# A change to a kernel

A Trainium2 kernel in raw Bass. Each change is traced through the code before it is run; then its result is given, and at the end why.

## The inputs

From the reference program:

~~~python
D_MODEL = 2048
BATCH = 1
SEQ = 256
DEPTH = 1
CHUNK = 64
EPS = 1e-6
MIX_WIDTH = D_MODEL
RET_HEAD_DIM = 128
RET_WIDTH = MIX_WIDTH // 2
RET_HEADS = RET_WIDTH // RET_HEAD_DIM
ROPE_BASE = 10000.0
SWA_HEAD_DIM = 64
SWA_WIDTH = MIX_WIDTH - RET_WIDTH
SWA_HEADS = SWA_WIDTH // SWA_HEAD_DIM
SWA_GQA_RATIO = 8
SWA_KV_HEADS = SWA_HEADS // SWA_GQA_RATIO
SWA_WINDOW = 128
WINDOW_CHUNKS = SWA_WINDOW // CHUNK
RET_COLS = 4 * RET_WIDTH
SWA_Q_COLS = SWA_HEADS * SWA_HEAD_DIM
SWA_KV_COLS = SWA_KV_HEADS * SWA_HEAD_DIM
SWA_COLS = SWA_Q_COLS + 2 * SWA_KV_COLS
IN_COLS = RET_COLS + SWA_COLS
D_FF = ((8 * D_MODEL // 3 + 255) // 256) * 256
CONV_WIDTH = 3
NEG_INF = -1e30
kernel_name = "hybrid_retention_swa_sink_convglu"
_drawn_inputs = setup_inputs
def setup_inputs(seed: int = 0) -> dict:
    key = jax.random.key(seed)
    ks = jax.random.split(key, 13)
    f32 = jnp.float32
    nrm = lambda k, shape: jax.random.normal(k, shape, f32)
    return {
        "x": nrm(ks[0], (BATCH, SEQ, D_MODEL)),
        "ln1": 1.0 + 0.02 * nrm(ks[1], (DEPTH, D_MODEL)),
        "w_in": nrm(ks[2], (DEPTH, D_MODEL, IN_COLS)) * D_MODEL ** -0.5,
        "b_swa": 0.02 * nrm(ks[3], (DEPTH, SWA_COLS)),
        "ret_gn": 1.0 + 0.02 * nrm(ks[4], (DEPTH, RET_WIDTH)),
        "sinks": nrm(ks[5], (DEPTH, SWA_HEADS)),
        "w_out": nrm(ks[6], (DEPTH, MIX_WIDTH, D_MODEL)) * MIX_WIDTH ** -0.5,
        "ln2": 1.0 + 0.02 * nrm(ks[7], (DEPTH, D_MODEL)),
        "w_ffn_in": nrm(ks[8], (DEPTH, D_MODEL, 2 * D_FF)) * D_MODEL ** -0.5,
        "conv_w": nrm(ks[9], (DEPTH, CONV_WIDTH, D_FF)) * CONV_WIDTH ** -0.5,
        "conv_b": 0.02 * nrm(ks[10], (DEPTH, D_FF)),
        "w_ffn_out": nrm(ks[11], (DEPTH, D_FF, D_MODEL)) * D_FF ** -0.5,
        "ln_f": 1.0 + 0.02 * nrm(ks[12], (D_MODEL,)),
    }
def setup_inputs(seed=0):
    import zlib
    import numpy as np
    out = dict(_drawn_inputs(seed))
    spreads = {}
    factors = {'ln1': 2.961,
     'b_swa': 12.85,
     'ret_gn': 6.66,
     'sinks': 64.0,
     'ln2': 10.507,
     'conv_b': 14.99,
     'ln_f': 8.467}
    for name, (base, spread) in spreads.items():
        noise = np.random.default_rng([zlib.crc32(name.encode()), seed]).standard_normal(out[name].shape)
        drawn = base * np.exp(spread * noise) if base else spread * noise
        out[name] = __import__('jax').numpy.asarray(drawn.astype(out[name].dtype))
    for name, factor in factors.items():
        out[name] = (out[name] * factor).astype(out[name].dtype)
    return out
~~~

## The kernel

This version passes the check below. Parts that the changes do not touch are left out, as marked.

~~~python
from contextlib import ExitStack
import numpy as np
import concourse.bass as bass
from concourse import mybir
F32 = mybir.dt.float32
F32R = mybir.dt.float32r
BF16 = mybir.dt.bfloat16
I32 = mybir.dt.int32
ALU = mybir.AluOpType
ACT = mybir.ActivationFunctionType
AX_X = mybir.AxisListType.X
P = 128
D_MODEL = 2048
SEQ = 256
TOK = SEQ // P
KT = D_MODEL // P
COLS = 512
EPS = 1e-6
# ... lines 19 to 31 left out
GROUPS = D_FF // COLS
FT = COLS // P
BLOCKS = D_MODEL // COLS
# ... lines 35 to 46 left out
FFN_TILE = OUT_TILE + 8 * BLOCKS
GROUP_TILES = 16
DOWN_TILE = FFN_TILE + GROUP_TILES * GROUPS
FFT = D_FF // P
TILES = DOWN_TILE + 2 * FFT
PAIR_RING = 3
DOWN_PAIRS = FFT // 2
LAST_PAIR = 2 * DOWN_PAIRS - 1
S_PAIRS = list(range(3, 18, 2))
# ... lines 56 to 62 stand in the diff
C_GN = C_LN2 + KT
C_QB = C_GN + RET_HEADS
C_CB = C_QB + PAIRS
C_W01 = C_CB + D_FF // P
C_W2 = C_W01 + 2 * (D_FF // P)
N_COLS = C_W2 + D_FF // P
COL_SETS = [(C_LN1, C_LN2), (C_LN2, C_W01), (C_W01, C_W2), (C_W2, N_COLS)]
# ... lines 70 to 76 stand in the diff
TURN_AFTER = {17: 0, 19: 1, 26: 2}
def is_seven(pair):
    return pair % DOWN_PAIRS in S_SLOT
def sevens_before(pair):
    return sum(is_seven(p) for p in range(pair))
def is_head_tile(n):
    return HEAD_TILE <= n < OUT_TILE
def landed_value(n):
    return 16 * sum(2 if is_head_tile(m) else 1 for m in range(n % RAW, n + 1, RAW))
def build(nc, x, ln1, w_in, b_swa, ret_gn, sinks, w_out, ln2, w_ffn_in, conv_w, conv_b, w_ffn_out,
          ln_f, ident_in, rope_in, mask_in, decay_in, y):
    x_v = x.rearrange("b (t p) d -> (b p) t d", p=P)
    y_v = y.rearrange("b (t p) d -> (b p) t d", p=P)
# ... lines 90 to 92 left out
    w_ffn_in_v = w_ffn_in.rearrange("l (t p) n -> (l p) t n", p=P)
    w_ffn_out_v = w_ffn_out.rearrange("l (t p) n -> (l p) t n", p=P)
    b_swa_row = b_swa.rearrange("l n -> (l n)")
    with ExitStack() as ctx:
        def sb(name, shape, dt=F32, scope=ctx):
            return scope.enter_context(nc.sbuf_tensor(name, shape, dt))
        def sem(name):
            return ctx.enter_context(nc.semaphore(name))
# ... lines 101 to 111 stand in the diff
        w_lo = sb("w_lo", [P, SPLIT, 2 * COLS], F32R)
        part1 = ctx.enter_context(ExitStack())
        def s1(name, shape, dt=F32):
            return sb(name, shape, dt, part1)
        h_both = s1("h_both", [P, KT, 2, SEQ], F32R)
        h_hi, h_lo = h_both[:, :, 0, :], h_both[:, :, 1, :]
        mix_hi = s1("mix_hi", [P, KT, SEQ], F32R)
        mix_lo = s1("mix_lo", [P, KT, SEQ], F32R)
# ... lines 120 to 159 left out
        w_hi_third = sb("w_hi_third", [P, 2, 2 * COLS], F32R)
# ... lines 161 to 163 left out
        last_squares = sb("last_squares", [P, 2, SEQ])
        under_h = sb("under_h", [P, COLS])
        over_g = ctx.enter_context(ExitStack())
        y_tok = sb("y_tok", [P, TOK, D_MODEL], scope=over_g)
        lnf_row = sb("lnf_row", [P, D_MODEL], scope=over_g)
# ... lines 169 to 174 left out
        u_sum = sb("u_sum", [P, COLS], scope=over_sums)
# ... lines 176 to 182 left out
        def pair_hi(r):
            return (w_hi[:, 0:2, :], w_hi[:, 2:4, :], w_hi_third[:])[r % PAIR_RING]
        def pair_lo(r):
            return (w_lo[:, 0:2, :], w_lo[:, 2:4, :], w_lo_third[:])[r % PAIR_RING]
# ... lines 187 to 189 left out
        def part_hi(r):
            return (g_hi[:, 0], g_hi[:, 1], g_hi_third[:])[r % PAIR_RING]
        def part_lo(r):
            return (g_lo[:, 0], g_lo[:, 1], g_lo_third[:])[r % PAIR_RING]
# ... lines 194 to 198 left out
        acc0, acc1, bank_s, bank_tr = (ctx.enter_context(nc.psum_tensor(name, [P, 2, COLS], F32))
# ... lines 200 to 203 left out
        a_banks, b_banks = (acc0, bank_s), (acc1, bank_tr)
# ... lines 205 to 207 left out
        tile_used = sem("tile_used")
# ... lines 209 to 212 left out
        x_landed = [sem(f"x_landed{c}") for c in range(BLOCKS)]
# ... lines 214 to 229 left out
        sumsq_ready = sem("sumsq_ready")
# ... lines 231 to 284 left out
        sq_sum_ready = sem("sq_sum_ready")
        rest_ready = sem("rest_ready")
# ... lines 287 to 295 left out
        g_ready = sem("g_ready")
        g_hi_ready = sem("g_hi_ready")
        g_lo_ready = sem("g_lo_ready")
        g_sums_ready = sem("g_sums_ready")
        t_sum_ready = sem("t_sum_ready")
        t_hi_ready = sem("t_hi_ready")
        t_lo_ready = sem("t_lo_ready")
        u_ready = sem("u_ready")
# ... lines 304 to 309 stand in the diff
        y_stored = sem("y_stored")
        block = ctx.enter_context(nc.Block())
        @block.sync
        def _(sp):
            def free_raw(n):
                if not isinstance(n, int) or n >= RAW:
                    sp.wait_ge(lo_ready, n - RAW + 1)
            def load(n, slot, source):
# ... lines 318 to 328 left out
            def load_q(n):
                b, k = divmod(n - Q_TILE, 8)
# ... lines 331 to 339 left out
            def load_down_static(m):
                n = DOWN_TILE + m - RAW
                if n >= DOWN_TILE and is_seven((n - DOWN_TILE) // 2):
                    sp.wait_ge(t_sum_ready, 4 * sevens_before((n - DOWN_TILE) // 2 + 1))
                load_down(DOWN_TILE + m, (DOWN_TILE + m) % RAW, m % FFT, m // FFT)
            def load_half(half, x_sem, kv_sem):
                own, w = slice(half * SEQ, (half + 1) * SEQ), slice(half * COLS, (half + 1) * COLS)
                sp.dma_start(x_res[:, :, own], x_v[:, :, own]).then_inc(x_sem, 16)
# ... lines 348 to 351 left out
            for c in range(1, BLOCKS):
                own = slice(c * COLS, (c + 1) * COLS)
                sp.dma_start(x_res[:, :, own], x_v[:, :, own]).then_inc(x_landed[c], 16)
# ... lines 355 to 377 left out
                    load_up(f * GROUP_TILES + (n + k), (n + k) % RAW, k, f * COLS + COLS)
                for k in range(8):
                    load_up(f * GROUP_TILES + (n + 8 + k), (n + 8 + k) % RAW, k, f * COLS + (COLS + D_FF))
            for m in range(16):
                load_down_static(m)
            for m in range(16, 2 * FFT):
                load_down_static(m)
                if m == 2 * (DOWN_PAIRS + 14) + 1:
# ... lines 386 to 392 stand in the diff
        @block.tensor
        def _(pe):
            mm, turn = nc.tensor.matmul, nc.tensor.transpose
            def three_pass(out, lhs_hi, lhs_lo, rhs_hi, rhs_lo, first, last):
                mm(out, lhs_hi, rhs_hi, start=first, stop=False, skip_group_check=True)
                mm(out, lhs_hi, rhs_lo, start=False, stop=False, skip_group_check=True)
                return mm(out, lhs_lo, rhs_hi, start=False, stop=last, skip_group_check=True)
            def half_tile(t, slot, banks, act_hi, act_lo, row_blocks, first, last):
                width = 2 * COLS // len(row_blocks)
                for q, kt in enumerate(row_blocks):
                    own, w = slice(t * P, (t + 1) * P), slice(q * width, (q + 1) * width)
                    ins = three_pass(banks[t][:, 0:width], act_hi[:, kt, own], act_lo[:, kt, own],
# ... lines 405 to 407 left out
            def tile(n, slot, banks, act_hi, act_lo, row_blocks, first, last):
                pe.wait_ge(lo_ready, n + 1)
                half_tile(0, slot, banks, act_hi, act_lo, row_blocks, first, last)
                half_tile(1, slot, banks, act_hi, act_lo, row_blocks, first, last).then_inc(tile_used, 1)
            def x_turn(g, before):
                if g >= 4:
                    pe.wait_ge(h_lo_ready, before + g - 3)
                for q in range(2):
                    for t in range(TOK):
                        c = (2 * g + q) * P
                        ins = turn(turn_banks[g % 4][:, (2 * q + t) * P:(2 * q + t + 1) * P],
                                   x_res[:, t, c:c + P], ident[:])
                ins.then_inc(h_turned, 1)
            def cols_turn(i, bank):
                c0, c1 = COL_SETS[i]
                return turn(bank[:, c0:c1], rows[0:c1 - c0, i, :], ident[0:c1 - c0, 0:c1 - c0])
# ... lines 424 to 426 left out
            def kv_half(m, half):
# ... lines 428 to 432 left out
                for t in range(TOK):
                    own = slice(t * P, (t + 1) * P)
                    for q in (2 * half, 2 * half + 1):
                        kt, w = 4 * m + q, slice(q * KV_COLS, (q + 1) * KV_COLS)
                        ins = three_pass(acc[1][t][:, 0:KV_COLS], h_hi[:, kt, own], h_lo[:, kt, own],
                                         w_hi[:, m, w], w_lo[:, m, w], kt == 0, kt == KT - 1)
                if half == 1:
                    ins.then_inc(tile_used, 1)
# ... lines 441 to 467 left out
            def up_tile(n, slot, banks, k):
# ... lines 469 to 488 left out
                ins.then_inc(tile_used, 1)
# ... lines 490 to 616 left out
            def down_part(r, half, t, c, banks, first, last):
                own, block = slice(c * COLS, (c + 1) * COLS), 2 * half + t
                return three_pass(banks[c][:, t, :], part_hi(r)[:, block, :], part_lo(r)[:, block, :],
                                  pair_hi(r)[:, half, own], pair_lo(r)[:, half, own], first, last)
            def eight_products(r, banks, first=False, last=False):
                pe.wait_ge(g_lo_ready, r + 1)
                for half in range(2):
                    pe.wait_ge(lo_ready, DOWN_TILE + 2 * r + (half + 1 if r < 2 else 2))
                    for t in range(TOK):
                        for c in range(2):
                            ins = down_part(r, half, t, c, banks, first and half == 0, last and half == 1)
                    ins.then_inc(tile_used, 1)
            def seven_products(r, banks, others, first, last):
                hi_g, lo_g, hi_b, lo_b = part_hi(r), part_lo(r), pair_hi(r), pair_lo(r)
                left, right = slice(0, COLS), slice(COLS, 2 * COLS)
                def product(out, block, rhs_hi, rhs_lo, starts, stops):
                    return three_pass(out, hi_g[:, block, :], lo_g[:, block, :], rhs_hi, rhs_lo, starts, stops)
                pe.wait_ge(g_lo_ready, r + 1)
                pe.wait_ge(lo_ready, DOWN_TILE + 2 * r + 2)
                product(others[0][:, 0, :], 0, hi_b[:, 0, left], lo_b[:, 0, left], first, last)
                product(banks[0][:, 0, :], 2, hi_b[:, 1, left], lo_b[:, 1, left], False, False)
                product(banks[1][:, 0, :], 6, hi_b[:, 1, right], lo_b[:, 1, right], False, False)
                product(others[0][:, 1, :], 1, hi_b[:, 0, right], lo_b[:, 0, right], first, last)
                pe.wait_ge(t_lo_ready, sevens_before(r) + 1)
                product(others[1][:, 1, :], 5, t_hi[:, 0, :], t_lo[:, 0, :], first, last)
                product(others[1][:, 0, :], 4, t_hi[:, 1, :], t_lo[:, 1, :], first, last)
                product(banks[0][:, 1, :], 3, t_hi[:, 2, :], t_lo[:, 2, :], False, False).then_inc(tile_used, 2)
            def down_pair(r, banks, others):
                p = r % DOWN_PAIRS
                if is_seven(r):
                    seven_products(r, banks, others, p == S_PAIRS[0], p == S_PAIRS[-1])
                else:
                    eight_products(r, banks, p == 0, p == DOWN_PAIRS - 1)
            for k in range(8):
                pe.wait_ge(h_lo_ready, KT // 2 + max(k + 1, 6))
                up_tile(FFN_TILE + k, (FFN_TILE + k) % SPLIT, a_banks, k)
# ... lines 653 to 661 left out
            for k in range(8):
                up_tile(FFN_TILE + 8 + k, (FFN_TILE + 8 + k) % SPLIT, b_banks, k)
            with pe.Fori(0, GROUPS - 1) as f:
                n = FFN_TILE + GROUP_TILES
                up_group(f + 1, f * GROUP_TILES + n, n % SPLIT)
            pe.wait_ge(a_sum_ready, GROUPS * 2)
            for r in range(DOWN_PAIRS):
                if r == S_PAIRS[0]:
# ... lines 670 to 689 stand in the diff
            run = nc.scalar.activation
            def hi(n, turn=0, tiles=0, landings=0):
                if n >= TILES:
                    return
                act.wait_ge(raw_landed[n % RAW], turn * landings + landed_value(n))
                if n >= SPLIT:
                    act.wait_ge(tile_used, turn * tiles + (n - SPLIT + 1))
                run(w_hi[:, n % SPLIT, :], raw[:, n % RAW, :], ACT.Copy).then_inc(hi_ready, 1)
            def hi_half(m, half):
# ... lines 699 to 702 left out
                own = slice(half * COLS, (half + 1) * COLS)
                run(w_hi[:, m, own], raw[:, m, own], ACT.Copy).then_inc((half_hi_ready, hi_ready)[half], 1)
            def turned_hi(g, column, count):
                act.wait_ge(h_turned, count)
                for q in range(2):
                    kt = 2 * g + q
                    ins = run(h_hi[:, kt, :], turn_banks[g % 4][:, q * SEQ:(q + 1) * SEQ], ACT.Copy,
                              scale=cols[:, column + kt:column + kt + 1])
                ins.then_inc(h_hi_ready, 1)
            def to_sbuf(parity, last_tile, ready):
                act.wait_ge(tile_used, last_tile + 1)
                for t in range(TOK):
                    run(proj[:, parity, t, :, :], acc[parity][t][:].rearrange("p (g n) -> p g n", g=4),
                        ACT.Copy, scale=rstd[:, t:t + 1]).then_inc(ready, 1)
# ... lines 717 to 719 left out
            run(gate_t[:, 0, 0:1], ret_p[:, 0:1], ACT.Copy)
# ... lines 721 to 727 left out
            for t in range(TOK):
                hi(SPLIT + 1 + t)
                if t:
                    act.wait_ge(sumsq_ready, t)
                run(x_squares, x_res[:, t, :], ACT.Square, accum_out=sumsq[:, t, 0:1]).then_inc(sumsq_ready, 1)
            for n in range(SPLIT + 1 + TOK, Q_TILE + 12):
                hi(n)
            def q_copy(b):
                act.wait_ge(tile_used, Q_TILE + 8 * (b + 1))
# ... lines 737 to 749 left out
            def tanh_gate(s, j):
                act.wait_ge(head_in_sbuf, s * TOK + TOK)
                run(gate_t[:], proj[:, j, :, 3, :], ACT.Tanh, scale=0.5).then_inc(gate_t_ready, 1)
            def exp_scores(s):
                act.wait_ge(sink_in_ready, s + 1)
                for c in range(4):
                    b, a = divmod(c, 2)
                    keys = slice(b * WINDOW, (b + 1) * WINDOW)
                    run(probs[:, a, keys], probs[:, a, keys], ACT.Exp, bias=neg_max[:, c:c + 1],
                        accum_out=p_sum[:, c:c + 1]).then_inc(probs_ready, 1)
                run(sink_e[:], sink_in[:], ACT.Exp).then_inc(probs_ready, 1)
# ... lines 761 to 767 left out
            def qk_out(s):
                act.wait_ge(qk_turned, s + 1)
                run(qk_t[:], bank_t[:].rearrange("p (w n) -> p w n", w=2), ACT.Copy).then_inc(qk_t_ready, 1)
            def probs_out(s):
                act.wait_ge(probs_turned, s + 1)
                run(p_t[:], bank_s0[:].rearrange("p (a b n) -> p a b n", a=2, b=2), ACT.Copy).then_inc(p_t_ready, 1)
# ... lines 774 to 804 left out
            def square_sum(b, t, added, count, before):
                act.wait_ge(added, count)
                act.wait_ge(sumsq_ready, before)
                run(squares, x_res[:, t, b * COLS:(b + 1) * COLS].rearrange("p (a n) -> p a n", a=2),
                    ACT.Square, accum_out=sumsq[:, t, b:b + 1]).then_inc(sumsq_ready, 1)
            def last_square_sum(c, t, i):
                act.wait_ge(ffn_added, i + 1)
                act.wait_ge(sumsq_ready, TOK + TOK * BLOCKS + i)
                run(last_squares[:], x_res[:, t, c * COLS:(c + 1) * COLS].rearrange("p (a n) -> p a n", a=2),
                    ACT.Square, accum_out=sumsq[:, t, c:c + 1]).then_inc(sumsq_ready, 1)
# ... lines 815 to 825 left out
            def half_copy(banks, group, half, ready):
# ... lines 827 to 829 left out
                run(sums[:, own, :], banks[half][:, :, SEQ:2 * SEQ], ACT.Copy).then_inc(ready, 1)
# ... lines 831 to 842 left out
            def g_round(r):
                if r >= PAIR_RING:
                    act.wait_ge(tile_used, DOWN_TILE + 2 * (r - PAIR_RING + 1))
# ... lines 846 to 851 left out
            def hi_pair(r):
                for n in (DOWN_TILE + 2 * r, DOWN_TILE + 2 * r + 1):
                    act.wait_ge(raw_landed[n % RAW], landed_value(n))
                act.wait_ge(tile_used, DOWN_TILE + 2 * max(0, r - PAIR_RING + 1))
# ... lines 856 to 858 left out
                run(pair_hi(r), pair_raw(r), ACT.Copy).then_inc(hi_ready, 2)
                if is_seven(r):
                    if k:
                        before = max(p for p in range(r) if is_seven(p))
                        act.wait_ge(tile_used, DOWN_TILE + 2 * (before + 1))
                    act.wait_ge(t_sum_ready, 4 * k + 4)
                    run(t_hi[:], t_sum[:], ACT.Copy).then_inc(t_hi_ready, 1)
            def b_copies(group, tiles_before):
                act.wait_ge(tile_used, tiles_before)
                for half in range(2):
                    half_copy(b_banks, group, half, b_copied)
            def up_group(group, n, turn, last=False):
                for k in range(GROUP_TILES):
                    if k == 0:
                        b_copies(group - 1, turn * GROUP_TILES + n)
                    if k == 8:
                        act.wait_ge(tile_used, turn * GROUP_TILES + (n + 8))
                        for half in range(2):
                            half_copy(a_banks, group, half, a_copied)
# ... lines 878 to 888 left out
            act.wait_ge(tile_used, FFN_TILE + 8)
            for half in range(2):
                half_copy(a_banks, 0, half, a_copied)
# ... lines 892 to 900 left out
            b_copies(GROUPS - 1, DOWN_TILE)
            for r in range(2, LAST_PAIR + 1):
                g_round(r)
                hi_pair(r)
                if r in X_OUT_AT:
                    sweep = r // DOWN_PAIRS
                    others = (b_banks, a_banks)[sweep]
                    act.wait_ge(tile_used, DOWN_TILE + 2 * (sweep * DOWN_PAIRS + S_PAIRS[-1] + 1))
                    run(u_sum[:], others[0][:, 0, :], ACT.Copy).then_inc(u_ready, 1)
                if r == DOWN_PAIRS + 2:
                    for t in range(2 * TOK):
# ... lines 912 to 929 stand in the diff
            def lo(n, turn=0, tiles=0):
                if n >= TILES:
                    return
                dve.wait_ge(hi_ready, turn * tiles + (n + 1))
                tt(w_lo[:, n % SPLIT, :], raw[:, n % RAW, :], w_hi[:, n % SPLIT, :].bitcast(F32),
                   ALU.subtract).then_inc(lo_ready, 1)
            def lo_half(m, half):
                dve.wait_ge((half_hi_ready, hi_ready)[half], m + 1)
                own = slice(half * COLS, (half + 1) * COLS)
                tt(w_lo[:, m, own], raw[:, m, own], w_hi[:, m, own].bitcast(F32),
                   ALU.subtract).then_inc((half_lo_ready, lo_ready)[half], 1)
            def turned_lo(g, column, count):
                dve.wait_ge(h_hi_ready, count)
                for q in range(2):
                    kt = 2 * g + q
                    ins = stt(out=h_lo[:, kt, :], in0=turn_banks[g % 4][:, q * SEQ:(q + 1) * SEQ],
                              scalar=cols[:, column + kt:column + kt + 1], in1=h_hi[:, kt, :].bitcast(F32),
                              op0=ALU.mult, op1=ALU.subtract)
                ins.then_inc(h_lo_ready, 1)
            def inverse_root(call, value, out, last_done, own=slice(0, TOK)):
                steps = 0
                guess, less_half, product = root_y[:, own], root_h[:, own], root_t[:, own]
# ... lines 952 to 955 left out
                    dve.wait_ge(root_step, call * ROOT_STEPS + steps)
                ts(less_half, value, -0.5, None, ALU.mult)
                then_wait(ts(guess.bitcast(I32), value.bitcast(I32), -0.5, ROOT_MAGIC, ALU.mult, ALU.add))
                for newton in range(3):
                    then_wait(tt(product, guess, guess, ALU.mult))
                    then_wait(tt(product, product, less_half, ALU.mult))
                    if newton < 2:
# ... lines 963 to 978 stand in the diff
                ts(less_half, meansq[:, own], -0.5, None, ALU.mult)
                ts(guess.bitcast(I32), meansq[:, own].bitcast(I32), -0.5, ROOT_MAGIC, ALU.mult, ALU.add
                   ).then_inc(root_step, 1)
                for newton in range(3):
                    dve.wait_ge(root_step, steps + 2 * newton + 1)
                    stt(out=product, in0=guess, scalar=less_half, in1=guess, op0=ALU.mult, op1=ALU.mult
                        ).then_inc(root_step, 1)
                    dve.wait_ge(root_step, steps + 2 * newton + 2)
                    if newton < 2:
                        stt(out=guess, in0=product, scalar=1.5, in1=guess, op0=ALU.add, op1=ALU.mult
                            ).then_inc(root_step, 1)
                stt(out=rstd[:, own], in0=product, scalar=1.5, in1=guess, op0=ALU.add, op1=ALU.mult
                    ).then_inc(rstd_ready, 1)
            def inverse_rms(squares_counted, which, own=slice(0, TOK)):
                dve.wait_ge(sumsq_ready, squares_counted)
                if which == 1:
                    sums = sumsq[:, :, 0]
                else:
                    nc.vector.reduce_sum(sq_sum[:, own], sumsq[:, own, :], AX_X).then_inc(sq_sum_ready, 1)
                    dve.wait_ge(sq_sum_ready, which - 1)
                    sums = sq_sum[:, own]
                ts(meansq[:, own], sums, 1.0 / D_MODEL, EPS, ALU.mult, ALU.add).then_inc(meansq_ready, 1)
                dve.wait_ge(meansq_ready, which)
                inverse_root(0 if which == 1 else RET_HEADS + which - 1, meansq[:, own], rstd[:, own], rstd_ready, own)
            def cols_out(bank, c0, c1, which):
                dve.wait_ge(cols_turned, which)
                nc.vector.tensor_copy(cols[:, c0:c1], bank[:, c0:c1]).then_inc(cols_ready, 1)
# ... lines 1006 to 1015 left out
            ts(cols[:, C_GN:C_GN + RET_HEADS], cols[:, C_GN:C_GN + RET_HEADS], 0.5, None,
               ALU.mult).then_inc(gain_ready, 1)
# ... lines 1018 to 1021 left out
            dve.wait_ge(tile_used, Q_TILE)
            dve.wait_ge(bias_landed, 16)
            dve.wait_ge(rstd_ready, 1)
            for t in range(TOK):
                stt(out=kv_tok[:, t, :], in0=acc[1][t][:, 0:KV_COLS], scalar=rstd[:, t:t + 1], in1=kv_bias[:],
                    op0=ALU.mult, op1=ALU.add).then_inc(kv_ready, 1)
# ... lines 1028 to 1043 left out
            def q_out(b):
                for half in range(2):
# ... lines 1046 to 1048 left out
                    tt(own, (a_banks, b_banks)[b][half][:, :, 0:SEQ], own, ALU.add).then_inc(q_summed, 1)
                    dve.wait_ge(q_summed, done)
                    tt(own, own, q_rstd_row[:].unsqueeze(1).broadcast_to([P, 2, SEQ]), ALU.mult).then_inc(q_scaled, 1)
                    dve.wait_ge(q_scaled, done)
                    for pair in (first, first + 1):
                        ts(q_t[:, pair, :], q_t[:, pair, :], cols[:, C_QB + pair:C_QB + pair + 1], SWA_DIM ** -0.5,
                           ALU.add, ALU.mult).then_inc(q_ready, 1)
# ... lines 1056 to 1063 left out
            ts(neg_sink[:], neg_sink[:], -1.0, None, ALU.mult).then_inc(neg_sink_ready, 1)
# ... lines 1065 to 1071 left out
            def mask_scores(s):
                dve.wait_ge(scores_done, s + 1)
                for a, bank in enumerate((bank_s0, bank_s1)):
                    tt(probs[:, a, :], bank[:, 0:TOK * WINDOW], mask[:], ALU.add).then_inc(masked, 1)
            def score_max(s, pair):
                dve.wait_ge(masked, s * 2 + 2)
                for b, keys in enumerate((slice(0, WINDOW), slice(WINDOW, 2 * WINDOW))):
                    nc.vector.reduce_max(row_max[:, 2 * b:2 * b + 2], probs[:, :, keys], AX_X).then_inc(row_max_ready, 1)
                sinks2 = neg_sink[:, bass.ds(pair * 2, 2)].unsqueeze(1).broadcast_to([P, TOK, 2])
                dve.wait_ge(row_max_ready, s * 2 + 2)
                stt(out=neg_max[:].rearrange("p (b a) -> p b a", b=TOK),
                    in0=row_max[:].rearrange("p (b a) -> p b a", b=TOK), scalar=-1.0, in1=sinks2,
                    op0=ALU.mult, op1=ALU.min).then_inc(neg_max_ready, 1)
# ... lines 1085 to 1087 left out
            def rotate(s, j):
                dve.wait_ge(head_in_sbuf, s * TOK + TOK)
                tt(rot_a[:], proj[:, j, :, 0:2, :],
                   rope[:, :, 0:1, :].broadcast_to([P, TOK, 2, P]), ALU.mult).then_inc(rot_a_ready, 1)
                dve.wait_ge(rot_a_ready, s + 1)
                dve.wait_ge(rot_b_ready, s * 4 + 4)
                tt(qk_rot[:], rot_a[:], rot_b[:], ALU.add).then_inc(rot_ready, 1)
            def swish(s, j):
                dve.wait_ge(gate_t_ready, s + 1)
                stt(out=gate[:], in0=gate_t[:], scalar=1.0, in1=proj[:, j, :, 3, :],
                    op0=ALU.add, op1=ALU.mult).then_inc(gate_ready, 1)
            def denominators(s):
                dve.wait_ge(probs_ready, s * 5 + 5)
                tt(denom[:], p_sum[:], sink_e[:], ALU.add).then_inc(denom_ready, 1)
                dve.wait_ge(denom_ready, s + 1)
                nc.vector.reciprocal(r_denom[:], denom[:]).then_inc(r_denom_ready, 1)
            def decay_scores(s):
                dve.wait_ge(ret_scores_done, s + 1)
                tt(ret_p[:, 0:2 * P].unsqueeze(1), bank_r[:, 0:2 * P].unsqueeze(1), decay[:, bass.ds(s, 1), :],
                   ALU.mult).then_inc(ret_p_ready, 1)
                tt(ret_p[:, 2 * P:3 * P].unsqueeze(1), bank_r[:, 2 * P:3 * P].unsqueeze(1),
                   decay[:, bass.ds(s, 1), 0:P], ALU.mult).then_inc(ret_p_ready, 1)
            def group_norm(s, split):
# ... lines 1111 to 1118 left out
                ts(o_var[:], o_mv[:, :, 1], EPS, None, ALU.add).then_inc(o_var_ready, 1)
# ... lines 1120 to 1122 left out
                for t in range(TOK):
                    ts(o_norm[:, t, :], bank_t[:, t * P:(t + 1) * P], o_mv[:, t, 0:1], o_rstd[:, t:t + 1],
                       ALU.subtract, ALU.mult).then_inc(o_norm_ready, 1)
            def mix_out(s, pair):
                dve.wait_ge(mix_hi_ready, s * 2 + 2)
                own, other = bass.ds(s, 1), bass.ds(pair + RET_HEADS, 1)
                stt(out=mix_lo[:, own, :], in0=bank_r[:, 0:SEQ].unsqueeze(1), scalar=cols[:, bass.ds(s + C_GN, 1)],
                    in1=mix_hi[:, own, :].bitcast(F32), op0=ALU.mult, op1=ALU.subtract).then_inc(mix_lo_ready, 1)
# ... lines 1131 to 1154 left out
            def add_block(b, last_tile, banks, added):
                dve.wait_ge(tile_used, last_tile + 1)
                for t in range(TOK):
                    own = x_res[:, t, b * COLS:(b + 1) * COLS]
                    tt(own, own, banks[t][:], ALU.add).then_inc(added, 1)
# ... lines 1160 to 1169 left out
            def sum_a(group, half):
                own = slice(2 * half, 2 * half + 2)
                dve.wait_ge(a_copied, group * 2 + (half + 1))
                tt(sums[:, own, :], a_banks[half][:, :, 0:SEQ], sums[:, own, :], ALU.add).then_inc(a_sum_ready, 1)
                dve.wait_ge(a_sum_ready, group * 2 + (half + 1))
                tt(sums[:, own, :], sums[:, own, :], rstd_row[:].unsqueeze(1).broadcast_to([P, 2, SEQ]),
                   ALU.mult).then_inc(a_norm_ready, 1)
# ... lines 1177 to 1189 left out
            def gate_b(group, half):
                own = slice(2 * half, 2 * half + 2)
                dve.wait_ge(b_copied, group * 2 + (half + 1))
                tt(sums[:, own, :], b_banks[half][:, :, 0:SEQ], sums[:, own, :], ALU.add).then_inc(b_sum_ready, 1)
                dve.wait_ge(b_sum_ready, group * 2 + (half + 1))
                dve.wait_ge(gate_ready2, group * 2 + (half + 1))
                tt(g_tok[:, bass.ds(group * FT + 2 * half, 2), :], sums[:, own, :], conv[:, own, :],
                   ALU.mult).then_inc(g_ready, 1)
# ... lines 1198 to 1204 left out
            def token_sums(k):
# ... lines 1206 to 1217 left out
                tt(out, in0, in1, op).then_inc(g_sums_ready, 1)
# ... lines 1219 to 1255 left out
            def weight_sums(r):
# ... lines 1257 to 1260 left out
                for n in (DOWN_TILE + 2 * r, DOWN_TILE + 2 * r + 1):
# ... lines 1262 to 1264 left out
                tt(t_sum[:, 0, :], b22, b12, ALU.subtract).then_inc(t_sum_ready, 1)
                tt(b12, b12, b11, ALU.subtract).then_inc(t_sum_ready, 1)
                dve.wait_ge(t_sum_ready, 4 * k + 2)
                tt(t_sum[:, 1, :], b22, b12, ALU.subtract).then_inc(t_sum_ready, 1)
                dve.wait_ge(t_sum_ready, 4 * k + 3)
                tt(t_sum[:, 2, :], b21, t_sum[:, 1, :], ALU.subtract).then_inc(t_sum_ready, 1)
            def lo_pair(r):
                dve.wait_ge(hi_ready, DOWN_TILE + 2 * r + 2)
                tt(pair_lo(r), pair_raw(r), pair_hi(r).bitcast(F32), ALU.subtract).then_inc(lo_ready, 2)
                if is_seven(r):
                    dve.wait_ge(t_hi_ready, sevens_before(r) + 1)
                    tt(t_lo[:], t_sum[:], t_hi[:].bitcast(F32), ALU.subtract).then_inc(t_lo_ready, 1)
            def others_out(sweep):
                others = (b_banks, a_banks)[sweep]
                x_0, x_1, x_2, x_3 = others[0][:, 0, :], others[0][:, 1, :], others[1][:, 0, :], others[1][:, 1, :]
                c0, c1 = (slice((2 * sweep + c) * COLS, (2 * sweep + c + 1) * COLS) for c in range(2))
                y11, y21, y_2 = x_res[:, 0, c0], x_res[:, 1, c0], x_res[:, :, c1]
                y2_ = x_res[:, 1, 2 * sweep * COLS:2 * (sweep + 1) * COLS].rearrange("p (c n) -> p c n", c=2)
                done = sweep * X_ADDS
                def wide(ap):
                    return ap.unsqueeze(1).broadcast_to([P, 2, COLS])
                dve.wait_ge(tile_used, DOWN_TILE + 2 * (sweep * DOWN_PAIRS + S_PAIRS[-1] + 1))
                dve.wait_ge(u_ready, sweep + 1)
                tt(u_sum[:], u_sum[:], x_2, ALU.add).then_inc(x_added, 1)
                tt(y11, y11, x_0, ALU.add).then_inc(x_added, 1)
                dve.wait_ge(x_added, done + 1)
                tt(y_2, y_2, wide(u_sum[:]), ALU.add).then_inc(x_added, 1)
                tt(y21, y21, u_sum[:], ALU.add).then_inc(x_added, 1)
                dve.wait_ge(x_added, done + 3)
# ... lines 1294 to 1299 stand in the diff
            def times_gain(c, t, count):
                own = slice(c * COLS, (c + 1) * COLS)
                dve.wait_ge(ffn_added, count)
                tt(y_tok[:, t, own], x_res[:, t, own], lnf_row[:, own], ALU.mult).then_inc(scaled, 1)
            for r in range(2, LAST_PAIR + 1):
                g_rest(r)
# ... lines 1306 to 1313 stand in the diff
                    for i in range(2 * TOK):
                        add_out(i // TOK, i % TOK, a_banks)
                if r == DOWN_PAIRS + GAIN_AT:
# ... lines 1317 to 1334 stand in the diff
                nc.gpsimd.tensor_copy(q_now[:, j, :].unsqueeze(1), q_t[:, bass.ds(pair, 1), :]).then_inc(q_now_ready, 1)
            def attention_step(s, j, next_pair):
                pool.wait_ge(head_in_sbuf, s * TOK + TOK)
                for t in range(TOK):
                    for half in range(2):
                        own, other = slice(64 * half, 64 * half + 64), slice(64 - 64 * half, 128 - 64 * half)
                        nc.gpsimd.tensor_tensor(rot_b[:, t, :, own], proj[:, j, t, 0:2, other],
                                                rope[:, t, 1:2, own].broadcast_to([P, 2, 64]),
                                                ALU.mult).then_inc(rot_b_ready, 1)
# ... lines 1344 to 1348 left out
                nc.gpsimd.tensor_tensor(mix_tok[:], gate[:], o_norm[:], ALU.mult).then_inc(ret_ready, 1)
            for source, at, count in ((ln2, C_LN2, KT), (ret_gn, C_GN, RET_HEADS), (conv_b, C_CB, D_FF // P)):
                pool.dma_start(rows[at - C_LN2:at - C_LN2 + count, 1, :],
# ... lines 1352 to 1357 left out
            pool.wait_ge(x_landed[BLOCKS - 1], 16)
# ... lines 1359 to 1372 left out
            def scale_gate(group):
                for half in range(2):
                    own = slice(2 * half, 2 * half + 2)
                    pool.wait_ge(gelu_ready, group * 2 + (half + 1))
                    nc.gpsimd.tensor_tensor(conv[:, own, :], conv[:, own, :],
                                            rstd_row[:].unsqueeze(1).broadcast_to([P, 2, SEQ]),
                                            ALU.mult).then_inc(gate_ready2, 1)
# ... lines 1380 to 1383 left out
    half = RET_DIM // 2
# ... lines 1385 to 1397 left out
    return (np.eye(P, dtype=np.float32), rope.astype(np.float32), mask.astype(np.float32),
            np.ascontiguousarray(decay.transpose(1, 0, 2)).astype(np.float32))
# ... lines 1400 to 1414 left out
~~~

## The check

Each version is built for the chip and then run in the instruction-level simulator with its race detector on. The run must end, and the outputs must be finite and agree with the reference within bounds. A version can fail by a data race, a semaphore race, a deadlock, NaN or inf, wrong values, a read of memory that it has not written, or a refusal by the build. The simulator fills memory that was never written with NaN and refuses most reads of bytes that still belong to an earlier tile.

## Change 1, to the kernel above

~~~diff
--- before.py
+++ after.py
@@ -56,7 +56,8 @@
 S_SLOT = {pair: i for i, pair in enumerate(S_PAIRS)}
 S_SUMS = 4
 X_ADDS = 6
-X_OUT_AT = (20, 43)
+X_LAST = 8
+X_OUT_AT = (20, 42)
 GAIN_AT = 18
 C_LN1 = 0
 C_LN2 = C_LN1 + KT
@@ -70,7 +71,7 @@
 OUT_ROWS = [(0, 1), (2, 3), (4, 5), (8, 9), (10, 12), (13, 14), (6, 11), (7, 15)]
 OUT_NEEDS = [6, 6, 6, 6, 6, 6, 7, 8]
 Y_PARTS0 = [slice(0, 1024), slice(1024, 2048)]
-Y_PARTS1 = [slice(0, 512), slice(512, 1280), slice(1280, 2048)]
+Y_PARTS1 = [slice(0, 512), slice(512, 1536), slice(1536, 2048)]
 LAST_BANKS = [(2, 0), (3, 0), (2, 1), (3, 1)]
 OUT_ORDER = ([(0, t) for t in range(7)] + [(1, t) for t in range(7)] + [(0, 7), (1, 7)]
              + [(b, t) for b in (2, 3) for t in range(8)])
@@ -101,11 +102,12 @@
         ident = sb("ident", [P, P])
         cols = sb("cols", [P, N_COLS])
         sumsq = sb("sumsq", [P, TOK, BLOCKS])
+        last_sumsq = sb("last_sumsq", [P, 2])
         sq_sum = sb("sq_sum", [P, TOK])
         meansq = sb("meansq", [P, TOK])
         rstd = sb("rstd", [P, TOK])
         root_y, root_h, root_t = (sb(f"root_{c}", [P, TOK]) for c in "yht")
-        to_2048 = sb("to_2048", [P, 72])
+        to_2048 = sb("to_2048", [P, 64])
         x_res = sb("x_res", [P, TOK, D_MODEL])
         raw = sb("raw", [P, RAW, 2 * COLS])
         w_hi = sb("w_hi", [P, SPLIT, 2 * COLS], F32R)
@@ -304,6 +306,8 @@
         x_added = sem("x_added")
         ffn_added = sem("ffn_added")
         last_done = sem("last_done")
+        half_added = sem("half_added")
+        half_squared = sem("half_squared")
         scaled = sem("scaled")
         y_by_act = sem("y_by_act")
         y_by_dve = sem("y_by_dve")
@@ -386,7 +390,7 @@
                     sp.wait_ge(g_lo_ready, DOWN_PAIRS + 12)
                     sp.dma_start(lnf_row[:], ln_f.partition_broadcast(P)).then_inc(lnf_landed, 16)
             for t, part, ready, count in ((0, Y_PARTS0[0], y_by_act, 1), (0, Y_PARTS0[1], y_by_act, 2),
-                                          (1, Y_PARTS1[0], y_by_dve, 1), (1, Y_PARTS1[1], y_by_dve, 2)):
+                                          (1, Y_PARTS1[0], y_by_dve, 1), (1, Y_PARTS1[2], y_by_dve, 2)):
                 sp.wait_ge(ready, count)
                 sp.dma_start(y_v[:, t, part], y_tok[:, t, part]).then_inc(y_stored, 16)
             sp.wait_ge(y_stored, 5 * 16)
@@ -670,20 +674,28 @@
                     pe.wait_ge(b_sum_ready, GROUPS * 2)
                 down_pair(r, a_banks, b_banks)
             pe.wait_ge(x_added, X_ADDS)
-            for r in range(DOWN_PAIRS, LAST_PAIR - 1):
+            for r in range(DOWN_PAIRS, LAST_PAIR - 2):
                 if r == DOWN_PAIRS + S_PAIRS[0]:
                     pe.wait_ge(ffn_added, 2 * TOK)
                 down_pair(r, b_banks, a_banks)
-            for c, m in ((0, 84), (0, 85), (0, 86), (1, 84), (1, 85), (1, 86), (0, 87), (1, 87)):
+            for c, m in ((0, 82), (0, 83), (0, 84), (0, 85), (1, 82), (1, 83), (1, 84), (1, 85),
+                         (0, 86), (0, 87), (1, 86), (1, 87)):
                 if c == 0:
                     pe.wait_ge(lo_ready, DOWN_TILE + 2 * (m // 2) + 2)
                     pe.wait_ge(g_lo_ready, m // 2 + 1)
                 ins = down_part(m // 2, m % 2, 0, c, b_banks, False, m == 87)
                 if m == 87:
                     ins.then_inc(last_done, 1)
-            for c in range(2):
-                for m in range(84, 88):
-                    ins = down_part(m // 2, m % 2, 1, c, b_banks, False, m == 87)
+            for m in range(82, 88):
+                ins = down_part(m // 2, m % 2, 1, 0, b_banks, False, m == 87)
+            ins.then_inc(last_done, 1)
+            for q in range(2):
+                for m in range(82, 88):
+                    r, half = divmod(m, 2)
+                    own = slice(COLS + q * SEQ, COLS + (q + 1) * SEQ)
+                    ins = three_pass(b_banks[1][:, 1, q * SEQ:(q + 1) * SEQ], part_hi(r)[:, 2 * half + 1, :],
+                                     part_lo(r)[:, 2 * half + 1, :], pair_hi(r)[:, half, own],
+                                     pair_lo(r)[:, half, own], False, m == 87)
                 ins.then_inc(last_done, 1)
         @block.scalar
         def _(act):
@@ -912,18 +924,23 @@
                         last_square_sum(t // TOK, t % TOK, t)
             def scale_out(t, part):
                 run(y_tok[:, t, part], y_tok[:, t, part], ACT.Copy, scale=rstd[:, t:t + 1]).then_inc(y_by_act, 1)
-            for i, (c, t) in enumerate(LAST_BANKS):
+            for i, (c, t) in enumerate(LAST_BANKS[0:3]):
                 last_square_sum(c, t, 2 * TOK + i)
                 if (c, t) == (BLOCKS - 1, 0):
                     act.wait_ge(rstd_ready, 3)
                     act.wait_ge(scaled, TOK * 2 + 2)
                     scale_out(0, Y_PARTS0[0])
-            scale_out(0, Y_PARTS0[1])
+                    scale_out(0, Y_PARTS0[1])
+            for q in range(2):
+                act.wait_ge(half_added, q + 1)
+                act.wait_ge(sumsq_ready, TOK + TOK * BLOCKS + 2 * TOK + 3)
+                run(last_squares[:, q, :], x_res[:, 1, 3 * COLS + q * SEQ:3 * COLS + (q + 1) * SEQ],
+                    ACT.Square, accum_out=last_sumsq[:, q:q + 1]).then_inc(half_squared, 1)
             act.wait_ge(rstd_ready, 4)
-            act.wait_ge(scaled, TOK * BLOCKS)
-            scale_out(1, Y_PARTS1[2])
+            act.wait_ge(scaled, TOK * BLOCKS - 1)
+            scale_out(1, Y_PARTS1[1])
             act.wait_ge(y_by_act, 3)
-            act.dma_start(y_v[:, 1, Y_PARTS1[2]], y_tok[:, 1, Y_PARTS1[2]]).then_inc(y_stored, 16)
+            act.dma_start(y_v[:, 1, Y_PARTS1[1]], y_tok[:, 1, Y_PARTS1[1]]).then_inc(y_stored, 16)
         @block.vector
         def _(dve):
             tt, ts, stt = nc.vector.tensor_tensor, nc.vector.tensor_scalar, nc.vector.scalar_tensor_tensor
@@ -963,16 +980,17 @@
                         then_wait(stt(out=guess, in0=product, scalar=1.5, in1=guess, op0=ALU.add, op1=ALU.mult))
                 assert steps == ROOT_STEPS
                 stt(out=out, in0=product, scalar=1.5, in1=guess, op0=ALU.add, op1=ALU.mult).then_inc(last_done, 1)
-            def last_inverse_rms(t, before, count, which):
+            def other_squares(t, before, which):
                 own = slice(t, t + 1)
-                guess, less_half, product = root_y[:, own], root_h[:, own], root_t[:, own]
                 dve.wait_ge(sumsq_ready, before)
                 nc.vector.reduce_sum(sq_sum[:, own], sumsq[:, own, 0:BLOCKS - 1], AX_X).then_inc(sq_sum_ready, 1)
                 dve.wait_ge(sq_sum_ready, which - 1)
                 ts(sq_sum[:, own], sq_sum[:, own], 1.0 / D_MODEL, EPS, ALU.mult, ALU.add).then_inc(rest_ready, 1)
+            def last_inverse_rms(t, last_sum, which):
+                own = slice(t, t + 1)
+                guess, less_half, product = root_y[:, own], root_h[:, own], root_t[:, own]
                 dve.wait_ge(rest_ready, t + 1)
-                dve.wait_ge(sumsq_ready, count)
-                ts(meansq[:, own], sumsq[:, t, BLOCKS - 1:BLOCKS], 1.0 / D_MODEL, sq_sum[:, own], ALU.mult, ALU.add
+                ts(meansq[:, own], last_sum, 1.0 / D_MODEL, sq_sum[:, own], ALU.mult, ALU.add
                    ).then_inc(meansq_ready, 1)
                 dve.wait_ge(meansq_ready, which)
                 steps = (RET_HEADS + 2) * ROOT_STEPS + t * LAST_STEPS
@@ -1294,6 +1312,28 @@
                 tt(y_2, y_2, wide(x_1), ALU.add).then_inc(x_added, 1)
                 dve.wait_ge(x_added, done + 5)
                 tt(y2_, y2_, wide(x_3), ALU.add).then_inc(x_added, 1)
+            def last_others_out(part):
+                x_0, x_1, x_2, x_3 = a_banks[0][:, 0, :], a_banks[0][:, 1, :], a_banks[1][:, 0, :], a_banks[1][:, 1, :]
+                c0, c1 = (slice((2 + c) * COLS, (3 + c) * COLS) for c in range(2))
+                y11, y12, y21, y22 = x_res[:, 0, c0], x_res[:, 0, c1], x_res[:, 1, c0], x_res[:, 1, c1]
+                y2_ = x_res[:, 1, 2 * COLS:4 * COLS].rearrange("p (c n) -> p c n", c=2)
+                if part == 0:
+                    dve.wait_ge(tile_used, DOWN_TILE + 2 * (DOWN_PAIRS + S_PAIRS[-1] + 1))
+                    dve.wait_ge(u_ready, 2)
+                    tt(u_sum[:], u_sum[:], x_2, ALU.add).then_inc(x_added, 1)
+                    tt(y11, y11, x_0, ALU.add).then_inc(x_added, 1)
+                    dve.wait_ge(x_added, X_ADDS + 1)
+                    tt(y12, y12, u_sum[:], ALU.add).then_inc(x_added, 1)
+                if part == 1:
+                    dve.wait_ge(x_added, X_ADDS + 3)
+                    tt(y12, y12, x_1, ALU.add).then_inc(x_added, 1)
+                    tt(y22, y22, u_sum[:], ALU.add).then_inc(x_added, 1)
+                    tt(y21, y21, u_sum[:], ALU.add).then_inc(x_added, 1)
+                if part == 2:
+                    dve.wait_ge(x_added, X_ADDS + 5)
+                    tt(y22, y22, x_1, ALU.add).then_inc(x_added, 1)
+                    dve.wait_ge(x_added, X_ADDS + 7)
+                    tt(y2_, y2_, x_3.unsqueeze(1).broadcast_to([P, 2, COLS]), ALU.add).then_inc(x_added, 1)
             def add_out(c, t, banks):
                 own = x_res[:, t, c * COLS:(c + 1) * COLS]
                 tt(own, own, banks[c % 2][:, t, :], ALU.add).then_inc(ffn_added, 1)
@@ -1306,8 +1346,10 @@
                 if r < LAST_PAIR and is_seven(r + 1):
                     weight_sums(r + 1)
                 lo_pair(r)
-                if r in X_OUT_AT:
-                    others_out(r // DOWN_PAIRS)
+                if r == X_OUT_AT[0]:
+                    others_out(0)
+                if r == X_OUT_AT[1]:
+                    last_others_out(0)
                 if r == DOWN_PAIRS + 1:
                     dve.wait_ge(tile_used, DOWN_TILE + FFT)
                     dve.wait_ge(x_added, X_ADDS)
@@ -1317,18 +1359,38 @@
                     dve.wait_ge(lnf_landed, 16)
                     for i in range(2 * TOK):
                         times_gain(i // TOK, i % TOK, i + 1)
-            dve.wait_ge(x_added, 2 * X_ADDS)
-            for i, (c, t) in enumerate(LAST_BANKS):
+            last_others_out(1)
+            dve.wait_ge(x_added, X_ADDS + X_LAST - 2)
+            counted = TOK + TOK * BLOCKS + TOK * 2
+            for i, (c, t) in enumerate(LAST_BANKS[0:3]):
+                if c == BLOCKS - 1:
+                    other_squares(t, counted + i, 3 + t)
                 dve.wait_ge(last_done, i + 1)
                 add_out(c, t, b_banks)
                 times_gain(c, t, 2 * TOK + i + 1)
-                if (c, t) == (BLOCKS - 1, 0):
-                    last_inverse_rms(0, TOK + TOK * BLOCKS + TOK * 2 + i, TOK + TOK * BLOCKS + TOK * 2 + i + 1, 3)
-            last_inverse_rms(1, TOK + TOK * BLOCKS + TOK * BLOCKS - 1, TOK + TOK * BLOCKS + TOK * BLOCKS, 4)
+                if c == BLOCKS - 1:
+                    dve.wait_ge(sumsq_ready, counted + i + 1)
+                    last_inverse_rms(t, sumsq[:, t, BLOCKS - 1:BLOCKS], 3 + t)
+                    last_others_out(2)
+                    dve.wait_ge(x_added, X_ADDS + X_LAST)
+            for q in range(2):
+                own = x_res[:, 1, 3 * COLS + q * SEQ:3 * COLS + (q + 1) * SEQ]
+                dve.wait_ge(last_done, 4 + q)
+                tt(own, own, b_banks[1][:, 1, q * SEQ:(q + 1) * SEQ], ALU.add).then_inc(half_added, 1)
+            dve.wait_ge(sumsq_ready, counted + 3)
+            nc.vector.reduce_sum(sq_sum[:, 1:2], sumsq[:, 1, 0:BLOCKS - 1], AX_X).then_inc(sq_sum_ready, 1)
+            dve.wait_ge(sq_sum_ready, 3)
+            dve.wait_ge(half_squared, 1)
+            tt(sq_sum[:, 1:2], sq_sum[:, 1:2], last_sumsq[:, 0:1], ALU.add).then_inc(sq_sum_ready, 1)
+            dve.wait_ge(sq_sum_ready, 4)
+            ts(sq_sum[:, 1:2], sq_sum[:, 1:2], 1.0 / D_MODEL, EPS, ALU.mult, ALU.add).then_inc(rest_ready, 1)
+            dve.wait_ge(half_squared, 2)
+            last_inverse_rms(1, last_sumsq[:, 1:2], 4)
             dve.wait_ge(rstd_ready, 4)
-            dve.wait_ge(scaled, TOK * BLOCKS)
-            for part in Y_PARTS1[0:2]:
-                ts(y_tok[:, 1, part], y_tok[:, 1, part], rstd[:, 1:2], None, ALU.mult).then_inc(y_by_dve, 1)
+            dve.wait_ge(scaled, TOK * BLOCKS - 1)
+            ts(y_tok[:, 1, Y_PARTS1[0]], y_tok[:, 1, Y_PARTS1[0]], rstd[:, 1:2], None, ALU.mult).then_inc(y_by_dve, 1)
+            stt(out=y_tok[:, 1, Y_PARTS1[2]], in0=x_res[:, 1, Y_PARTS1[2]], scalar=rstd[:, 1:2],
+                in1=lnf_row[:, Y_PARTS1[2]], op0=ALU.mult, op1=ALU.mult).then_inc(y_by_dve, 1)
         @block.gpsimd
         def _(pool):
             def query_copy(j, pair):
~~~

### Trace

1. Hunks in order.
- Constants: `X_LAST = 8`; `X_OUT_AT` (20, 43) becomes (20, 42); `Y_PARTS1` becomes 0:512, 512:1536, 1536:2048.
- New `last_sumsq` [P, 2]; `to_2048` shrinks by 8 columns; new semaphores `half_added`, `half_squared`.
- SP: the second `y_by_dve` store takes `Y_PARTS1[2]`.
- PE: the `down_pair` loop ends one pair earlier; the tail covers m = 82..87; `b_banks[1][:, 1, :]` is written in two halves q; `last_done` gets five increments.
- ACT: three `last_square_sum`, two half squares into `last_sumsq`, scale and store of `Y_PARTS1[1]`.
- DVE: `other_squares` is split from `last_inverse_rms`; `last_others_out` has three parts; two half adds from PSUM; final `ts` and `stt` into `y_tok`.

2. Numbers. D_FF = 5632, FFT = 44, DOWN_PAIRS = 22, LAST_PAIR = 43, TOK = 2, BLOCKS = 4, SEQ = 256, COLS = 512. `counted` = 2 + 8 + 4 = 14. `acc1` and `bank_tr` are [P, 2, 512] fp32, so each `[:, t, :]` is 2 KiB per partition, exactly one bank. SBUF changes by +8 and −32 bytes per partition, too small to need a sum.

3. PE ring. The loop runs r = 22..40; the tail uses pairs 41, 42, 43 in slots 2, 0, 1 of `PAIR_RING` = 3, all distinct. Does anything wait for `tile_used` from pair 41, which no longer increments? `g_round(43)` and `hi_pair(43)` wait for DOWN_TILE + 2·41 = DOWN_TILE + 82, reached after pair 40. The `u_sum` copy waits for DOWN_TILE + 2·(22 + 17 + 1) = +80, reached after pair 39. Pair 41 has p = 19, outside `S_PAIRS`, so the eight-product form is right for it. The tail waits on `lo_ready` and `g_lo_ready` at every c == 0 entry, and c == 1 entries come after the matching ones. The waits inside `g_rest` are left out.

4. `u_ready`. ACT at r = 42 has sweep 1 and copies `a_banks[0][:, 0, :]` after `tile_used` +80; DVE's `last_others_out(0)` waits for `u_ready` 2 and the same count. The two reads of x_0's bank are ordered by that wait.

5. `x_added` sequence. Sweep 0 gives 1..6. Part 0: u_sum (7), y11 (8), wait 7, y12 += u_sum (9). Part 1: wait 9, y12 += x_1 (10), y22 += u (11), y21 += u (12). Part 2: wait 11, y22 += x_1 (13), wait 13, `y2_` += x_3 (14) = X_ADDS + X_LAST. Sums: y11 gets x_0; y12 gets u, x_1; y21 gets u, x_3; y22 gets u, x_1, x_3, the same terms as `others_out`. `dve.wait_ge(x_added, X_ADDS + X_LAST - 2)` = 12 covers y21 and the token-0 blocks before `add_out(2, 0)`; the wait for 14 precedes `add_out(2, 1)`.

6. Tail loop on DVE. i = 0, (2,0): `last_done` 1, `ffn_added` 5, `scaled` 5. i = 1, (3,0): `other_squares(0, 15, 3)`; ACT's `last_square_sum(2, 0, 4)` brings `sumsq_ready` to 15; `sq_sum_ready` reaches 2 = which − 1; `rest_ready` 1. Then `last_done` 2, `ffn_added` 6, `scaled` 6, wait `sumsq_ready` 16, `rstd_ready` 3. i = 2, (2,1): `last_done` 3, `ffn_added` 7, `scaled` 7, ACT's square gives 17 = counted + 3. ACT's waits (`rstd_ready` 3, `scaled` 6, later `scaled` 7 and `rstd_ready` 4) all have producers that wait on nothing later. No cycle appears.

7. Token-1 rms. `reduce_sum` over `sumsq[:, 1, 0:3]` gives `sq_sum_ready` 3; the add of `last_sumsq[:, 0:1]` follows `half_squared` 1 and gives 4; `rest_ready` 2 = t + 1. `last_sumsq[:, 1:2]` is read after `half_squared` 2. Both columns are written by ACT's `accum_out` first. All 2048 columns are counted once. `last_squares[:, q, :]` is rewritten only after the `sumsq_ready` 17 wait, and the two q slices are disjoint.

8. Outputs. `y_tok[:, 1, 0:1536]` comes from `times_gain` of blocks 0, 1, 2, all inside `scaled` 7. ACT scales 512:1536 and DVE 0:512, disjoint. The `stt` writes 1536:2048 from `x_res`, after `half_squared` 2 (which follows `half_added` 2) and `rstd_ready` 4; its operands are SBUF tensors starting at partition 0. Stores: four from SP plus one from ACT make 5·16.

9. The two halves of `b_banks[1][:, 1, :]`. PE writes q = 0 into columns 0:256 (bytes 0..1023), 6 × 3 = 18 matmuls, and increments `last_done` to 4. With no wait, it goes on to q = 1, columns 256:512 (bytes 1024..2047), 18 more matmuls, then `last_done` 5. All have `start=False`, so the written bits stay set and each half accumulates properly.

10. Is DVE's read of half 0 kept apart from PE's writes of half 1? DVE runs `dve.wait_ge(last_done, 4 + q)` and then `tt(own, own, b_banks[1][:, 1, q * SEQ:(q + 1) * SEQ], ALU.add)`. For q = 0 the wait is 4, met as soon as half 0 is finished, which is the moment PE starts half 1. The PE q loop holds no wait on `half_added`, and DVE waits for 5 only before the second add. The read of bytes 0..1023 and the writes to bytes 1024..2047 lie in one 2 KiB bank on all 128 partitions, and no semaphore orders them.

11. Do disjoint columns make it safe? The Trainium skill, "PSUM — Partial Sum Buffer", states that a different address in the same bank and quadrant still collides, that a TensorE write against a VectorE read raises the collision error whether or not the columns overlap, and that guarding goes by bank, not address. The kernel is raw Bass, so no scheduler adds the edge. The old tail incremented `last_done` once per whole bank, so each DVE read met a finished bank while PE had moved to another; the split removes that property for the last bank.

12. The other tail reads: at `last_done` 1, 2, 3 DVE reads `acc1[:, 0]`, `bank_tr[:, 0]`, `acc1[:, 1]`, each finished, while PE writes a different bank. Part 1 and 2 read `a_banks`, last written by pair 39.

13. Weighing. Counts, values, first writes and stores close at the lines quoted. One fault stands: the q = 0 add reads `bank_tr[:, 1, 0:256]` unordered against PE's matmuls into `bank_tr[:, 1, 256:512]`. The missing order holds on every schedule, and DVE, with little to do after `times_gain(2, 1, 7)`, is likely to overlap in time. The forecast is a PSUM bank conflict reported as a data race; a pass needs a detector that goes by bytes only.

Verdict before the run: it fails with a data race (chance of passing: 22 in 100).

### Result

The version failed with a data race.

~~~text
PsumBankConflict: PSUM bank conflict (core 0): DVE READ(bank_tr) and the earlier PE WRITE(bank_tr) both use PSUM bank 7, partitions 0-31, and nothing orders them: the earlier instruction is PE instruction #5667 and engine DVE is only synchronized with PE instructions through #5649.
Prior Instruction I-4120 :  PE Matmult out=[dt.float32@bank_tr_set+768:[[1024, 128], [1, 256]]] in=[dt.float32r@w_hi_set+3840:[[4096, 128], [1, 256]], dt.float32r@g_lo_set+1408:[[2048, 128], [1, 128]]] start_tensor_calc=False stop_tensor_calc=True tile_size=(128, 128) tile_position=(0, 0)  update:S[last_done]++1
Current Instruction I-6922 : DVE TensorTensor wait:S[last_done]>=4 out=[dt.float32@x_res_set+3584:[[4096, 128], [1, 256]]] in=[dt.float32@x_res_set+3584:[[4096, 128], [1, 256]], dt.float32@bank_tr_set+512:[[1024, 128], [1, 256]]] op=AluOpType.add  update:S[half_added]++1
~~~

## Trying a fix

Step 10 found it: I-6922 reads `bank_tr+512` (q = 0) at `last_done` 4. I-4120, PE #5667, writes `+768` (q = 1), 18 matmuls past #5649. The first add needs count 5. Making PE wait for `half_added` instead would hold its last matmuls behind DVE.

~~~diff
--- before.py
+++ after.py
@@ -1376,5 +1376,5 @@
             for q in range(2):
                 own = x_res[:, 1, 3 * COLS + q * SEQ:3 * COLS + (q + 1) * SEQ]
-                dve.wait_ge(last_done, 4 + q)
+                dve.wait_ge(last_done, 5)
                 tt(own, own, b_banks[1][:, 1, q * SEQ:(q + 1) * SEQ], ALU.add).then_inc(half_added, 1)
             dve.wait_ge(sumsq_ready, counted + 3)
~~~

Count 5 comes with the last matmul of q = 1, so both half adds read a bank that PE has left. PE makes five increments and its tail waits on neither add, so no cycle forms. The split adds and squares, `last_others_out` and the new output parts stay. The remaining risk is a second fault after the first half add, in the token-1 sums, the root steps or the final `stt`; the printed counts there close. Chance of passing: 91 in 100.

The patched version passed the check.

The pass confirms that waiting for `last_done` 5 orders both half adds after the last write into bank 7, and the check found no second fault behind the first; the patched version was not run on a chip. It cures the fault. Given up is the overlap of the first half add with PE's q = 1 matmuls; no wait now needs count 4 itself. Another way is a separate bank for the tail's q = 1 matmuls, with a wait for that bank's earlier readers; the sums that pairs 22 to 40 left in bank 7 for those columns would then have to be added as well.

## Why change 1 failed

The Trainium skill, "PSUM — Partial Sum Buffer", gives the rule that decides the case: two engines must be ordered per bank × quadrant, even on disjoint columns. In the earlier passing kernel `last_done` rose once per finished bank, so DVE's reads met a bank that PE had left.

On a trn2 chip an overlap would raise `PSUM_COLLISION` (status 1004) and can corrupt the read, per that page (not run).

The trace in hindsight. Step 10 decided it, and step 11 supplied the per-bank rule. Step 9's count of 18 matmuls holds. Step 3 rested on the left-out waits of `g_rest`; step 5's match with `others_out` holds against all six of its adds, which are printed in the kernel and the diff, and the patched version keeps those sums. The doubt in step 13 is settled: between two engines in PSUM, the detector goes by bank and partitions, not by bytes. The trace named no second fault, and the run of the patched version showed none.

To carry over. When a PSUM output is split by columns so that another engine can read part of it early, check whether the parts share one 2 KiB bank. If they do, keep them apart, for example in one of these ways: the reader's wait covers every matmul into that bank × quadrant, or PE waits for the reader before its next matmul there, or the later part goes to another bank whose earlier readers are waited for.
